# A change to a kernel

A Trainium2 kernel in Tile for eight cores. Each change is traced through the code before it is run; then its result is given, and at the end why.

## The inputs

From the reference program:

~~~python
D_MODEL = 1024
BATCH = 1
SEQ = 512
DEPTH = 1
CTX_LEN = 256
GRID_W = 64
ATTN_HEADS = 8
ATTN_KV_HEADS = 2
ATTN_GROUP = ATTN_HEADS // ATTN_KV_HEADS
HEAD_DIM = 128
ROPE_AXIS_DIM = HEAD_DIM // 2
ROPE_THETA = 10000.0
Q_BLOCK = 128
GDN_HEADS = 8
GDN_DK = 128
GDN_DV = 128
GDN_CHUNK = 64
SHORT_CONV = 3
D_FF = 2816
FFN_CONV = 3
NORM_EPS = 1e-6
ATTN_Q_W = ATTN_HEADS * HEAD_DIM
ATTN_KV_W = ATTN_KV_HEADS * HEAD_DIM
GDN_QK_W = GDN_HEADS * GDN_DK
GDN_V_W = GDN_HEADS * GDN_DV
GDN_CONV_W = 2 * GDN_QK_W + GDN_V_W
IN_SPLITS = (ATTN_KV_W, ATTN_KV_W, GDN_CONV_W, 2 * GDN_HEADS, 2 * GDN_HEADS, ATTN_Q_W, GDN_V_W, 2 * D_MODEL)
CTX_COLS = 2 * ATTN_KV_W + GDN_CONV_W + 4 * GDN_HEADS
IN_COLS = CTX_COLS + ATTN_Q_W + GDN_V_W + 2 * D_MODEL
kernel_name = 'hybrid_gqa_gdn_convffn_prefix_block'
_drawn_inputs = setup_float32
def setup_float32(seed: int = 0) -> dict:
    key = jax.random.key(0)
    ks = jax.random.split(key, 22)
    f32 = jnp.float32
    def dense(k, shape, fan_in, s=1.0):
        return s * (fan_in ** -0.5) * jax.random.normal(k, shape, f32)
    dt = jnp.exp(jax.random.uniform(ks[10], (DEPTH, 2, GDN_HEADS), f32,
                                    minval=math.log(1e-3), maxval=math.log(1e-1)))
    return {
        'x': jax.random.normal(ks[0], (BATCH, SEQ, D_MODEL), f32),
        'c': jax.random.normal(ks[1], (BATCH, D_MODEL), f32),
        'ctx': jax.random.normal(ks[2], (BATCH, CTX_LEN, D_MODEL), f32),
        'c_ctx': jax.random.normal(ks[3], (D_MODEL,), f32),
        'w_mod': dense(ks[4], (DEPTH, D_MODEL, 6 * D_MODEL), D_MODEL, 0.5),
        'b_mod': 0.02 * jax.random.normal(ks[5], (DEPTH, 6 * D_MODEL), f32),
        'w_in': dense(ks[6], (DEPTH, D_MODEL, IN_COLS), D_MODEL),
        'q_norm_w': 1.0 + 0.05 * jax.random.normal(ks[7], (DEPTH, HEAD_DIM), f32),
        'k_norm_w': 1.0 + 0.05 * jax.random.normal(ks[8], (DEPTH, HEAD_DIM), f32),
        'conv_qkv_w': dense(ks[9], (DEPTH, SHORT_CONV, GDN_CONV_W), SHORT_CONV),
        'a_log': jnp.log(jax.random.uniform(ks[11], (DEPTH, 2, GDN_HEADS), f32, minval=1.0, maxval=16.0)),
        'dt_bias': dt + jnp.log(-jnp.expm1(-dt)),
        'gdn_norm_w': 1.0 + 0.05 * jax.random.normal(ks[12], (DEPTH, GDN_DV), f32),
        'w_pa': dense(ks[13], (DEPTH, ATTN_Q_W, D_MODEL), ATTN_Q_W),
        'w_pd': dense(ks[14], (DEPTH, GDN_V_W, D_MODEL), GDN_V_W),
        'w_out': dense(ks[15], (DEPTH, D_MODEL, D_MODEL), D_MODEL),
        'w_up': dense(ks[16], (DEPTH, D_MODEL, 2 * D_FF), D_MODEL),
        'ffn_conv_w': dense(ks[17], (DEPTH, FFN_CONV, 2 * D_FF), FFN_CONV),
        'ffn_conv_b': 0.02 * jax.random.normal(ks[18], (DEPTH, 2 * D_FF), f32),
        'w_down': dense(ks[19], (DEPTH, D_FF, D_MODEL), D_FF),
        'final_norm_w': 1.0 + 0.05 * jax.random.normal(ks[20], (D_MODEL,), f32),
    }
def setup_float32(seed=0):
    import zlib
    import numpy as np
    out = dict(_drawn_inputs(seed))
    spreads = {}
    factors = {'ctx': 5.821,
     'c_ctx': 3.131,
     'b_mod': 2.933,
     'q_norm_w': 8.0,
     'k_norm_w': 8.0,
     'gdn_norm_w': 8.0,
     'ffn_conv_b': 8.0}
    for name, (base, spread) in spreads.items():
        noise = np.random.default_rng([zlib.crc32(name.encode()), seed]).standard_normal(out[name].shape)
        drawn = base * np.exp(spread * noise) if base else spread * noise
        out[name] = jnp.asarray(drawn.astype(out[name].dtype))
    for name, factor in factors.items():
        out[name] = (out[name] * factor).astype(out[name].dtype)
    return out
def setup_inputs():
    return {k: jnp.asarray(v).astype(jnp.bfloat16) for k, v in setup_float32(0).items()}
~~~

## The kernel

This version passes the check below. Parts that the changes do not touch are left out, as marked.

~~~python
import numpy as np
import ml_dtypes
import concourse.bass as bass
from concourse import mybir
BF = mybir.dt.bfloat16
F32 = mybir.dt.float32
ALU = mybir.AluOpType
ACTF = mybir.ActivationFunctionType
AX = mybir.AxisListType
GROUPS = [list(range(8))]
EPS = 1e-6
ARENA = 206 * 1024
def input_shard_spec():
    r = ("core_a", "core_b", "hbm")
    return {
        "a_log": (None, None, r),
        "dt_bias": (None, None, r),
        "w_down": (None, r, None),
    }
def _consts():
    i = np.arange(128)
    ident = np.eye(128)
    tri_f = (i[:, None] <= i[None, :]).astype(np.float64)
    tri_b = (i[:, None] >= i[None, :]).astype(np.float64)
    str_f = (i[:, None] > i[None, :]).astype(np.float64)
    str_b = (i[:, None] < i[None, :]).astype(np.float64)
    ones = np.ones((128, 128))
    blocks = [ident, ones, tri_f, tri_b, str_f, str_b]
    for d in range(2):
        col = (i % 2) == d
        tgt = i + (1 if d == 0 else -1)
        blocks.append(ident - ((i[None, :] == tgt[:, None]) & col[:, None]))
    for d in range(2):
        for lv in range(1, 7):
            b = 1 << lv
            cols = i[((i // b) % 2) == d]
            tgt = (cols // b) + (1 if d == 0 else -1)
            blocks.append((i[:, None] == cols[None, :]).astype(np.float64) - ((i[:, None] // b) == tgt[None, :]))
    cb = np.concatenate(blocks, axis=1).astype(ml_dtypes.bfloat16)
    pair = ((i[:, None] % 32) == (i[None, :] % 32)).astype(np.float32)
    n = 512
    rows = n // 64
    rid = np.repeat(np.arange(rows, dtype=np.float32), 64)
    cid = np.tile(np.arange(64, dtype=np.float32), rows)
    inv = (np.float32(10000.0) ** (-np.arange(0, 64, 2, dtype=np.float32) / np.float32(64))).astype(np.float32)
    ang = np.stack([rid[:, None] * inv, cid[:, None] * inv], axis=1)
    cos, sin = np.cos(ang), np.sin(ang)
    C = np.stack([cos, cos], axis=2).reshape(n, 128)
    S = np.stack([-sin, sin], axis=2).reshape(n, 128)
    C = C.reshape(4, 128, 128).transpose(1, 0, 2).reshape(128, 512)
    S = S.reshape(4, 128, 128).transpose(1, 0, 2).reshape(128, 512)
    cf = np.concatenate([pair, C, S], axis=1).astype(np.float32)
    return cb, cf
class Arena:
    def __init__(self, pool, size):
        self.pool, self.size, self.used, self.peak, self.where = pool, size, [], 0, {}
    def reserve(self, off, n, a, b):
        self.used.append((off, n, a, b, "reserved"))
    def tile(self, shape, dt, name, a, b, at=None, forced=False):
        n = int(np.prod(shape[1:])) * (4 if dt == F32 else 2)
        n = (n + 31) // 32 * 32
        busy = sorted((o, o + m) for o, m, x, y, _ in self.used if not (y < a or x > b))
        off = 0
        if at is not None:
            off = at
            assert forced or all(hi <= off or off + n <= lo for lo, hi in busy), (name, off, n)
        for lo, hi in busy if at is None else ():
            if off + n <= lo:
                break
            off = max(off, hi)
        assert off + n <= self.size, (name, n, off, a, b)
        self.used.append((off, n, a, b, name))
        self.peak = max(self.peak, off + n)
        self.where[name] = off
        return self.pool.tile(list(shape), dt, name=name, offset=off)
def kernel(tc, ins, outs):
    nc = tc.nc
    cb_np, cf_np = _consts()
    cb_d = nc.inline_tensor(cb_np, name="cbconst")
    cf_d = nc.inline_tensor(cf_np, name="cfconst")
    eye_d = nc.inline_tensor(np.eye(8).astype(ml_dtypes.bfloat16), name="eyeconst")
    x = ins["x"][0]
    ctx = ins["ctx"][0]
    w_in = ins["w_in"][0]
    w_mod = ins["w_mod"][0]
    w_up = ins["w_up"][0]
    out = outs[0][0]
    A = nc.scalar
    V = nc.vector
    G = nc.gpsimd
    S = nc.sync
    PE = nc.tensor
    pid = S.partition_id()
    vpid = V.partition_id()
    from contextlib import ExitStack
    with ExitStack() as es:
        sb = es.enter_context(tc.sbuf_pool(name="sb", bufs=1))
        es_p = ExitStack()
        PP = {}
        def pools():
            PP["s"] = es_p.enter_context(tc.psum_pool(name="ps", bufs=5))
            PP["f"] = es_p.enter_context(tc.psum_pool(name="pf", bufs=3))
# ... lines 103 to 105 left out
        def T(name, shape, dt=BF, st=None, to=None, at=None, forced=False):
            return ar.tile(shape, dt, name, st, st if to is None else to, at, forced)
        NOSYNC = mybir.DependencyInfo(mybir.DependencyClass.NoSync, mybir.DependencyReason.DATA)
        phase = {"pre": None, "cur": []}
        def table(name, after=None):
            pre = A.preload_act_table_set(name)
            if after is not None:
                tc.add_manual_dep(pre.ins, after.ins.name, NOSYNC, reason="act table order")
            for i_ in phase["cur"]:
                tc.add_manual_dep(pre.ins, i_.ins.name, NOSYNC, reason="act table order")
            phase["pre"], phase["cur"] = pre, [pre]
        def act(*a, **k):
            i_ = A.activation(*a, **k)
            tc.add_manual_dep(i_.ins, phase["pre"].ins.name, NOSYNC, reason="act table order")
            phase["cur"].append(i_)
            return i_
        SILU_SET, LNEXP, EXPT = "silu_and_others", "natural_log_exp_and_others", "exp_and_others"
        epsc = {}
        def eps_col(v):
            return epsc[v][:]
        def rpow(out_, in_):
            n = in_.shape[1]
            return G.tensor_tensor(out_, in_, eps_col(-0.5)[0:in_.shape[0]].to_broadcast([in_.shape[0], n]), ALU.pow)
        def chain(*ins_):
            for a_, b_ in zip(ins_, ins_[1:]):
                tc.add_manual_dep(b_.ins, a_.ins.name, NOSYNC, reason="engine order")
        def rsqrt(out_, in_, scale, eps, st):
            src = T(f"rsq{nc.next_id()}", [128, in_.shape[1]], F32, st, st + 1)
            return V.tensor_scalar(src[:], in_, scale, eps, ALU.mult, ALU.add), rpow(out_, src[:])
        def sigmoid_tile(out_, in_, tmp):
            act(tmp, in_, ACTF.Exp, scale=-1.0)
            act(tmp, tmp, ACTF.Ln, bias=eps_col(1.0))
            act(out_, tmp, ACTF.Exp, scale=-1.0)
        def PS(shape=(128, 512), dt=F32):
            return PP["s"].tile(list(shape), dt, name="psg", tag="psg")
        def PF(shape=(128, 512), dt=F32):
            return PP["f"].tile(list(shape), dt, name="psf", tag="psf")
        def warm(n, rhs, after):
            junk = PS()
            prev = after
            for _ in range(n):
                i_ = PE.matmul(junk[:, 0:rhs.shape[1]], ident, rhs, start=True, stop=True)
                chain(prev, i_)
                prev = i_
            return i_
        def a2a(dst, src, stream):
            with tc.collective(replica_groups=GROUPS, shared_outs=[dst], sems=1, stream=stream) as cc:
                (rv,) = cc.sems
                inc = cc.remote_dma_broadcast_einops(dst, src, remote_sem=rv, rearrange="R p S f -> S p R f")
                cc.wait_inc(rv, inc, acquire=[dst])
        def ag(dst, src, stream):
            with tc.collective(replica_groups=GROUPS, shared_outs=[dst], sems=1, stream=stream) as cc:
                (rv,) = cc.sems
                inc = cc.remote_dma_broadcast_einops(dst, src, remote_sem=rv, repeat="R p f -> S p R f")
                cc.wait_inc(rv, inc, acquire=[dst])
        rowsc = T("rowsc", [16, 128], BF, 0)
        A.dma_start(out=rowsc[0:8, :], in_=ins["c"][0].rearrange("(a f) -> a f", f=128))
        A.dma_start(out=rowsc[8:16, :], in_=ins["c_ctx"][:].rearrange("(a f) -> a f", f=128))
        cb = T("cb", [128, 256], BF, 0, 9)
        A.dma_start(out=cb[:], in_=cb_d[:, 0:256])
        xt = [T(f"xt{i}", [128, 1024], BF, 0) for i in range(6)]
        XORD = [2, 3, 4, 5, 0, 1]
        def xload(i):
            S.dma_start(out=xt[i][:], in_=ctx[128 * i:128 * i + 128, :] if i < 2 else x[128 * i - 256:128 * i - 128, :])
        for i in XORD[:2]:
            xload(i)
        wm1 = T("wm1", [128, 8, 256], BF, 0)
        S.dma_start(out=wm1[:], in_=w_mod[:, bass.ds(pid * 256, 256)].rearrange("(k p) c -> p k c", p=128))
        rowsb = T("rowsb", [48, 128], BF, 0)
        S.dma_start(out=rowsb[:], in_=ins["b_mod"][0].rearrange("(a f) -> a f", f=128))
        rowsw = T("rowsw", [9, 128], BF, 0)
        for j in range(3):
            S.dma_start(out=rowsw[3 * j:3 * j + 3, :],
                        in_=ins["conv_qkv_w"][0][:, bass.ds(pid * 128 + 1024 * j, 128)])
        for i in XORD[2:]:
            xload(i)
        def wload(name, off, to):
            t = T(name, [128, 8, 128], BF, 0, to)
            i_ = S.dma_start(out=t[:], in_=w_in[:, bass.ds(off, 128)].rearrange("(k p) c -> p k c", p=128))
            if name != "wgk":
                held(i_)
            return t
        wgk = wload("wgk", pid * 128 + 1536, 1)
        hold = []
        def held(i_):
            if hold:
                tc.add_manual_dep(i_.ins, hold[0].ins.name, NOSYNC, reason="load order")
            else:
                hold.append(i_)
            return i_
        wdb32 = T("wdb32", [128, 8, 32], BF, 0, 1)
        held(S.dma_start(out=wdb32[:], in_=w_in[:, 3584:3616].rearrange("(k p) c -> p k c", p=128)))
        oneh = T("oneh", [128, 8], BF, 0, 1)
        held(S.dma_start(out=oneh[:], in_=eye_d[bass.ds(pid, 1), :].partition_broadcast(128)))
        al = T("al", [128, 2], BF, 0, 2)
        held(S.dma_start(out=al[:], in_=ins["a_log"][0].rearrange("a b -> (a b)").partition_broadcast(128)))
        dtb = T("dtb", [128, 2], BF, 0, 2)
        held(S.dma_start(out=dtb[:], in_=ins["dt_bias"][0].rearrange("a b -> (a b)").partition_broadcast(128)))
        wgv = wload("wgv", pid * 128 + 2560, 1)
        cm = T("cm", [128, cb_np.shape[1] - 256], BF, 0, 4)
        held(S.dma_start(out=cm[:], in_=cb_d[:, 256:cb_np.shape[1]]))
        wgq = wload("wgq", pid * 128 + 512, 4)
        wz = wload("wz", pid * 128 + 4640, 4)
        kvh = pid // 4
        waq = wload("waq", pid * 128 + 3616, 4)
        wak = wload("wak", kvh * 128, 4)
        wav = wload("wav", kvh * 128 + 256, 4)
        pairt = T("pairt", [128, 128], F32, 0, 9)
        held(S.dma_start(out=pairt[:], in_=cf_d[:, 0:128]))
        ctabt = T("ctabt", [128, 512], F32, 0, 4)
        held(S.dma_start(out=ctabt[:], in_=cf_d[:, 128:640]))
        stabt = T("stabt", [128, 512], F32, 0, 4)
        held(S.dma_start(out=stabt[:], in_=cf_d[:, 640:1152]))
        qw = T("qw", [128, 128], BF, 0, 4)
        held(S.dma_start(out=qw[:], in_=ins["q_norm_w"][0].partition_broadcast(128)))
        kw = T("kw", [128, 128], BF, 0, 4)
        held(S.dma_start(out=kw[:], in_=ins["k_norm_w"][0].partition_broadcast(128)))
        gnw = T("gnw", [128, 128], BF, 0, 4)
        held(S.dma_start(out=gnw[:], in_=ins["gdn_norm_w"][0].partition_broadcast(128)))
        xs = T("xs", [64, 1024], BF, 0, 4)
        held(S.dma_start(out=xs[:], in_=x[bass.ds(pid * 64, 64), :]))
        wm2 = T("wm2", [128, 8, 512], BF, 0, 5)
        held(S.dma_start(out=wm2[:], in_=w_mod[:, bass.ds(pid * 512 + 2048, 512)].rearrange("(k p) c -> p k c", p=128)))
        rows2 = T("rows2", [8, 352], BF, 0, 6)
        FT = [(0, 128), (128, 128), (256, 96)]
        for gv in range(2):
            held(S.dma_start(out=rows2[4 * gv:4 * gv + 3, :], in_=ins["ffn_conv_w"][0][:, bass.ds(pid * 352 + 2816 * gv, 352)]))
            held(S.dma_start(out=rows2[4 * gv + 3:4 * gv + 4, :], in_=ins["ffn_conv_b"][0:1, bass.ds(pid * 352 + 2816 * gv, 352)]))
        fwb = T("fwb", [128, 256], BF, 0, 9)
        for h in range(4):
            held(S.dma_start(out=fwb[32 * h:32 * h + 32, :],
                        in_=ins["final_norm_w"][256 * h:256 * h + 256].partition_broadcast(32)))
        def bigload(name, src, a, b, at=None):
            t = T(name, [128, 8, 1024], BF, a, b, at)
            held(S.dma_start(out=t[:], in_=src.rearrange("(k p) c -> p k c", p=128)))
            return t
        ident = cb[:, 0:128]
        ones = cb[:, 128:256]
        tri = [cm[:, 0:128], cm[:, 128:256]]
        strict = [cm[:, 256:384], cm[:, 384:512]]
        mask0 = [cm[:, 512:640], cm[:, 640:768]]
        def lvmask(d, lv):
            o = 768 + (d * 6 + lv - 1) * 64
            return cm[:, o:o + 64]
        pair = pairt[:]
        ctab = ctabt[:]
        stab = stabt[:]
        for v in (EPS, 1.0, 128 * EPS, -0.5):
            t = T(f"eps{len(epsc)}", [128, 1], F32, 0, 9)
            V.memset(t[:], v)
# ... lines 256 to 261 left out
        for t, n in ((xkl, 512), (xvl, 512), (xql, 512), (xkc, 256), (xvc, 256)):
            G.memset(t[:, 0:1], 0.0)
            G.memset(t[:, n + 1:n + 2], 0.0)
        def transp(out_ap, in_ap):
            return PE.transpose(out_ap, in_ap, ident)
        table(LNEXP)
# ... lines 268 to 283 left out
        SYNC = mybir.DependencyInfo(mybir.DependencyClass.Sync, mybir.DependencyReason.DATA)
        tc.add_manual_dep(hold[0].ins, m1s_w.ins.name, SYNC, reason="the modulation gather goes first")
# ... lines 286 to 304 left out
        for n_, i in enumerate(XORD):
# ... lines 306 to 333 left out
        hT = T("hT", [128, 8, 768], BF, 0, 4)
# ... lines 335 to 364 left out
        def proj_col(w, tok0, n, P=PS):
            t = P((128, n))
            for k in range(8):
                PE.matmul(t[:], w[:, k, :], hT[:, k, tok0:tok0 + n], start=(k == 0), stop=(k == 7))
            return t
# ... lines 370 to 380 left out
        for i_ in (V.tensor_copy(dtf[:], dtb[:]), V.tensor_copy(alf[:], al[:])):
            tc.add_manual_dep(i_.ins, ht_w.ins.name, NOSYNC, reason="after the modulation")
# ... lines 383 to 396 left out
        HALF = [[0, 1, 2], [3, 4, 5]]
        table(EXPT)
        def conv_tok(xl, xc, j0, chunks, P=PS):
            t = P((128, len(chunks), 128))
            for n_, c in enumerate(chunks):
                src, o = (xc, c * 128) if c < 2 else (xl, (c - 2) * 128)
                for j in range(3):
                    PE.matmul(t[:, n_, :], src[:, o + j:o + j + 128], dg[:, j0 + j, :], start=(j == 0), stop=(j == 2))
            return t
# ... lines 406 to 414 left out
        tnh = T("tnh", [128, 6, 128], F32, 1)
        def silu_conv(dst, xl, xc, j0, chunks, P=PS):
            y = conv_tok(xl, xc, j0, chunks, P)
            a, b = chunks[0], chunks[-1] + 1
            act(tnh[:, a:b, :], y[:], ACTF.Tanh)
            V.scalar_tensor_tensor(dst[:, a:b, :], tnh[:, a:b, :], 1.0, y[:], ALU.add, ALU.mult)
# ... lines 421 to 437 left out
        HALF = [[0, 1, 2], [3, 4, 5]]
# ... lines 439 to 465 left out
        STR = [(0, 0), (1, 0), (0, 3), (1, 3)]
        def half(ap, lv, sel):
            return ap.rearrange("p (m two b) -> p m two b", two=2, b=1 << lv)[:, :, sel, :]
        def halfu(ap, lv, sel):
            return ap.rearrange("p u (m two b) -> p u m two b", two=2, b=1 << lv)[:, :, :, sel, :]
        TB = [T(f"TB{s}", [128, 2, 3, 128], BF, 2, 4) for s in range(4)]
        Tm = [TB[s][:, 0, :, :] for s in range(4)]
        TT = [TB[s][:, 1, :, :] for s in range(4)]
        def TTc(d, c):
            return TT[d + 2 * (c // 3)][:, c % 3, :]
        def both(s, lv, sc):
            ap = TB[s][:]
            b = 1 << lv
            return bass.AP(ap.tensor, ap.offset + sc * b,
                           [list(ap.ap[0]), [384 + (1 - 2 * sc) * b, 2], [2 * b, 192 // b], [1, b]])
        ATI = [T(f"ATI{s}", [128, 3, 128], BF, 2, 3) for s in range(4)]
# ... lines 482 to 491 left out
        Q = [PS((128, 2, 3, 64)) for s in range(4)]
# ... lines 493 to 536 left out
        g_v2 = G.tensor_tensor(v2[:], vv[:], nk[:].unsqueeze(2).to_broadcast([128, 6, 128]), ALU.mult)
# ... lines 538 to 564 left out
        UW = [T(f"UW{d}", [128, 6, 256], BF, 4, 5) for d in range(2)]
        ORD = [[0, 1, 2, 3, 4, 5], [1, 0, 5, 4, 3, 2]]
        for pr in range(3):
            for d in range(2):
# ... lines 569 to 573 left out
                for n_, c in enumerate(cs):
                    if d == 0 and pr < 2:
                        V.tensor_scalar(UW[d][:, c, :], xp[:, n_, :], brk[:, d, c:c + 1], None, ALU.mult)
                    else:
                        A.mul(UW[d][:, c, :], xp[:, n_, :], brk[:, d, c:c + 1])
        MT = [T(f"MT{d}", [128, 6, 128], BF, 4) for d in range(2)]
        st = [[None] * 6 for _ in range(2)]
        mps = []
        for d in range(2):
            mp = PS((128, 4, 128))
            mps.append(mp)
            for n_ in range(4):
                c = ORD[d][1 + n_]
                PE.matmul(mp[:, n_, :], UW[d][:, c, 128:256], kd[d][:, c, :], start=True, stop=True)
        for n_ in range(4):
            for d in range(2):
                c = ORD[d][1 + n_]
                V.scalar_tensor_tensor(MT[d][:, c, :], ident, gl[:, d, c:c + 1], mps[d][:, n_, :], ALU.mult, ALU.subtract)
        for step in range(5):
            for d in range(2):
                c = ORD[d][step]
                sp_ = PS((128, 128))
                PE.matmul(sp_[:], kd[d][:, c, :], UW[d][:, c, 0:128], start=True, stop=(step == 0))
                if step > 0:
                    PE.matmul(sp_[:], MT[d][:, c, :], st[d][step][:], start=False, stop=True)
                s_new = T(f"st{d}_{step + 1}", [128, 128], BF, 4, 5)
                A.copy(s_new[:], sp_[:])
                st[d][step + 1] = s_new
        Qp = [T(f"Qp{d}", [128, 512], BF, 4, 5) for d in range(2)]
        for d in range(2):
            qp = PS()
            for l in range(4):
                PE.matmul(qp[:, 128 * l:128 * l + 128], UW[d][:, 2 + l, 128:256], pT[d][:, 128 * l:128 * l + 128], start=True, stop=True)
            V.tensor_tensor(Qp[d][:], qE[d][:], qp[:], ALU.subtract)
        def proj_tok(w, i, po):
            for k in range(8):
                PE.matmul(po, hT[:, k, 128 * i:128 * i + 128], w[:, k, :], start=(k == 0), stop=(k == 7))
        wgate = [bigload(f"wgate{g}", w_in[:, 5664 + 1024 * g:6688 + 1024 * g], 1, 4 + g) for g in range(2)]
        wpa = bigload("wpa", ins["w_pa"][0], 3, 6)
        wpd = bigload("wpd", ins["w_pd"][0], 4, 6)
        fa = T("fa", [128, 4, 128], F32, 3, 5)
        fb = T("fb", [128, 4, 128], F32, 3, 5)
        fc = T("fc", [128, 4, 128], F32, 3, 5)
        flat = lambda t: t[:].rearrange("p a b -> p (a b)")
        def rope(xn, a_, b_, o_):
            g_ = G.tensor_tensor(a_[:], xn[:], ctab.rearrange("p (l f) -> p l f", l=4), ALU.mult)
            for h in range(2):
                V.tensor_tensor(b_[:].rearrange("p l (a h f) -> p (l a) h f", a=2, h=2)[:, :, h, :],
                                xn[:].rearrange("p l (a h f) -> p (l a) h f", a=2, h=2)[:, :, 1 - h, :],
                                stab.rearrange("p (l a h f) -> p (l a) h f", l=4, a=2, h=2)[:, :, h, :], ALU.mult)
            V.tensor_tensor(o_[:], a_[:], b_[:], ALU.add)
            return g_
        def raw_gain(po, n, dst, w, ss):
            V.tensor_tensor(dst[:], po[:], w[:].unsqueeze(1).to_broadcast([128, n, 128]), ALU.mult)
            for a in range(n):
                A.activation(sqa[:, 0:128], po[:, a, :], ACTF.Square, accum_out=ss[:, a:a + 1])
        kps = PF((128, 4, 128))
        for l in range(4):
            proj_tok(wak, 2 + l, kps[:, l, :])
        kn = T("kn", [128, 4, 128], F32, 3, 5)
        kss = T("akss", [128, 6], F32, 3, 5)
        rkk = T("akr", [128, 6], F32, 3, 5)
        raw_gain(kps, 4, kn, kw, kss[:, 2:6])
        g_rope = rope(kn, fa, fc, kn)
        av = T("av", [128, 6, 128], BF, 3, 5)
        for g in range(2):
            vp = PF((128, 3, 128))
            for n_ in range(3):
                proj_tok(wav, 3 * g + n_, vp[:, n_, :])
            A.copy(av[:, 3 * g:3 * g + 3, :], vp[:])
        kcp = PF((128, 2, 128))
        for l in range(2):
            proj_tok(wak, l, kcp[:, l, :])
        knc = T("knc", [128, 2, 128], F32, 3, 5)
        raw_gain(kcp, 2, knc, kw, kss[:, 0:2])
        _, g_rkk = rsqrt(rkk[:], kss[:], 1.0 / 128, EPS, 3)
        kr = T("ako", [128, 6, 128], BF, 3, 5)
        for a in range(6):
            A.mul(kr[:, a, :], knc[:, a, :] if a < 2 else kn[:, a - 2, :], rkk[:, a:a + 1])
        qpz = PF((128, 4, 128))
        for l in range(4):
            proj_tok(waq, 2 + l, qpz[:, l, :])
        qss2 = T("aqss", [128, 4], F32, 3, 5)
        nrq = T("nrq", [128, 4], F32, 3, 5)
        rq = T("rq", [128, 4], F32, 3, 5)
        raw_gain(qpz, 4, fb, qw, qss2)
        qr = T("aqo", [128, 4, 128], BF, 3, 5)
        g_ropq = rope(fb, fa, fc, qr)
        _, g_rq = rsqrt(rq[:], qss2[:], 1.0, 128 * EPS, 3)
        V.tensor_scalar(nrq[:], rq[:], -1.0, None, ALU.mult)
        chain(g_rope, g_rkk, g_ropq, g_v2)
        fz = T("fz", [128, 4, 128], F32, 3, 5)
        gz = T("gz", [128, 4, 128], BF, 3, 6)
        zp = PF((128, 4, 128))
        for l in range(4):
            proj_tok(wz, 2 + l, zp[:, l, :])
        act(fz[:], zp[:], ACTF.Tanh, scale=0.5)
        V.scalar_tensor_tensor(fz[:], fz[:], 1.0, zp[:], ALU.add, ALU.mult)
        G.tensor_tensor(gz[:], fz[:], gnw[:].unsqueeze(1).to_broadcast([128, 4, 128]), ALU.mult)
        akT = T("akT", [128, 6, 128], BF, 3, 5)
        tp = PF((128, 6, 128), BF)
        for l in range(6):
            transp(tp[:, l, :], kr[:, l, :])
        V.tensor_copy(akT[:], tp[:])
        tp = PF((128, 4, 128), BF)
        for l in range(4):
            transp(tp[:, l, :], qr[:, l, :])
        aqT = T("aqT", [128, 4, 128], BF, 3, 5)
        V.tensor_copy(aqT[:], tp[:])
        tp = PF((128, 8, 64), BF)
        for k in range(8):
            xs_mm = PE.transpose(tp[:, k, :], xs[:, 128 * k:128 * k + 128], ident[0:64, 0:64])
        xsT = T("xsT", [128, 8, 64], BF, 3, 6)
        V.tensor_copy(xsT[:], tp[:])
        hsT = T("hsT", [128, 8, 64], BF, 3, 5)
        V.tensor_copy(hsT[:], hT[:, :, bass.ds(vpid * 64 + 256, 64)])
        def merge_mm(po, m0, n, w, rhs, o=0):
            for m in range(n):
                for k in range(8):
                    i_ = PE.matmul(po[:, m + o, :], w[:, k, 128 * (m0 + m):128 * (m0 + m) + 128], rhs[:, k, :],
                                   start=(k == 0), stop=(k == 7))
            return i_
        g0p = PF((128, 8, 64))
        merge_mm(g0p, 0, 8, wgate[0], hsT)
        gt0 = T("gt0", [128, 8, 64], F32, 3, 6)
        g0_w = act(gt0[:], g0p[:], ACTF.Tanh, scale=0.5)
        PTt = T("PTt", [128, 6, 512], BF, 5)
        akf = akT[:].rearrange("p c f -> p (c f)")
        es_p.close()
        es_a = ExitStack()
        p2 = es_a.enter_context(tc.psum_pool(name="p2", bufs=2))
        p1 = es_a.enter_context(tc.psum_pool(name="p1", bufs=3))
        pc_ = es_a.enter_context(tc.psum_pool(name="pc", bufs=1))
        def P1(shape, dt=F32):
            return p1.tile(list(shape), dt, name="p1", tag="p1")
        gt_ = [gt0]
        def gate(g, t):
            gt = T(f"gt{g}", [128, 8, 64], F32, 3, 6)
            av_o.append(act(gt[:], t[:], ACTF.Tanh, scale=0.5))
            gt_.append(gt)
# ... lines 714 to 718 left out
        aoT = T("aoT", [128, 512], BF, 5)
        rb = T("rb", [128, 512], F32, 5)
        dv, av_o, pe = [], [], []
        ts = [slice(128 * l, 128 * l + 128) for l in range(4)]
        col = lambda l, j: smx[:, 4 * l + j:4 * l + j + 1]
        scp = [None] * 4
        def rbp(l):
            return scp[2 + l % 2][:, l // 2, 384:512]
        def scores(l):
            sc_ = p2.tile([128, 2, 512], F32, name="p2", tag="p2")
            scp[l] = sc_
            for g in range(2):
                pe.append(PE.matmul(sc_[:, g, 0:384], aqT[:, l, :], akf[:, 384 * g:384 * g + 384], start=True, stop=True))
            dv.append(V.tensor_reduce(col(l, 0), sc_[:, :, 0:384], AX.XY, ALU.max))
            dv.append(V.tensor_scalar(col(l, 1), col(l, 0), nrq[:, l:l + 1], None, ALU.mult))
            av_o.append(act(pms[l][:].rearrange("p (g f) -> p g f", g=2), sc_[:, :, 0:384], ACTF.Exp,
                            bias=col(l, 1), scale=rq[:, l:l + 1], accum_out=col(l, 2)))
        def turned(l):
            tp = P1((128, 6, 128), BF)
            for c in range(6):
                pe.append(PE.transpose(tp[:, c, :], pms[l][:, 128 * c:128 * c + 128], ident))
            return tp
        def inverse(l):
            dv.append(V.reciprocal(col(l, 3), col(l, 2)))
            G.tensor_tensor(dgf[:, l, :], ident, col(l, 3).to_broadcast([128, 128]), ALU.mult)
        def spread(l):
            pe.append(PE.matmul(rbp(l), onef[:], dgf[:, l, :], start=True, stop=True))
        def values(l):
            for c in range(6):
                pe.append(PE.matmul(aop[:, ts[l]], av[:, c, :], PTt[:, c, ts[l]], start=(c == 0), stop=(c == 5)))
        def result(l, eng, lst):
            lst.append(eng(rb[:, ts[l]], rbp(l)))
            dv.append(V.tensor_tensor(aoT[:, ts[l]], aop[:, ts[l]], rb[:, ts[l]], ALU.mult))
        scores(0)
        scores(1)
        op = pc_.tile([128, 4, 128], F32, name="pco", tag="pco")
        for l in range(4):
            c = 2 + l
            for d in range(2):
                op_mm = PE.matmul(op[:, l, :], pT[d][:, 128 * l:128 * l + 128], UW[d][:, c, 0:128], start=(d == 0), stop=False)
            for d in range(2):
                op_mm = PE.matmul(op[:, l, :], Qp[d][:, 128 * l:128 * l + 128], st[d][ORD[d].index(c)][:], start=False, stop=(d == 1))
        pe.append(op_mm)
        sso = T("sso", [128, 4], F32, 4, 5)
        fo = T("fo", [128, 4], F32, 4, 5)
        for l in range(4):
            av_o.append(A.activation(sqa[:, 0:128], op[:, l, :], ACTF.Square, accum_out=sso[:, l:l + 1]))
        g1p = P1((128, 8, 64))
        pe.append(merge_mm(g1p, 0, 4, wgate[1], hsT))
        inverse(0)
        scores(2)
        x_ = av_o.pop()
        tp0 = turned(0)
        av_o.append(A.copy(PTt[:, :, ts[0]], tp0[:]))
        av_o.append(x_)
        inverse(1)
        dv.append(V.tensor_tensor(fo[:], sso[:], e3[:], ALU.add))
        dv.append(V.tensor_scalar(fo[:], fo[:], 4.0 / 128, None, ALU.mult))
        rpow(fo[:], fo[:])
        scores(3)
        tp1 = turned(1)
        dv.append(V.tensor_copy(PTt[:, :, ts[1]], tp1[:]))
        pe.append(merge_mm(g1p, 4, 4, wgate[1], hsT, 4))
        inverse(2)
        m2_ps = P1((128, 4))
        for j in range(4):
            for k in range(8):
                pe.append(PE.matmul(m2_ps[:, j:j + 1], wm2[:, k, 128 * j:128 * j + 128], cT[:, k:k + 1], start=(k == 0), stop=(k == 7)))
        m2s = T("m2s", [128, 4], F32, 3, 5)
        m2s_w = V.tensor_copy(m2s[:], m2_ps[:])
        dv.append(m2s_w)
        m2a = T("m2a", [128, 8, 4], F32, 3, 5)
        ag(m2a[:], m2s[:], "m2")
        go = T("go", [128, 4, 128], BF, 4, 5)
        for l in range(4):
            dv.append(V.scalar_tensor_tensor(go[:, l, :], op[:, l, :], fo[:, l:l + 1], gz[:, l, :], ALU.mult, ALU.mult))
        aop = pc_.tile([128, 512], F32, name="pco", tag="pco")
        tp2 = turned(2)
        dv.append(V.tensor_copy(PTt[:, :, ts[2]], tp2[:]))
        inverse(3)
        tp3 = turned(3)
        av_o.append(A.copy(PTt[:, 0:3, ts[3]], tp3[:, 0:3, :]))
        dv.append(V.tensor_copy(PTt[:, 3:6, ts[3]], tp3[:, 3:6, :]))
        values(0)
        values(1)
        spread(0)
        spread(2)
        spread(1)
        values(2)
        spread(3)
        values(3)
        tp = P1((128, 4, 128), BF)
        for l in range(4):
            pe.append(transp(tp[:, l, :], go[:, l, :]))
        goT = T("goT", [128, 512], BF, 4, 5)
        goT_w = V.tensor_copy(goT[:], tp[:].rearrange("p a b -> p (a b)"))
        dv.append(goT_w)
        gall = T("gall", [128, 8, 64], BF, 4, 6, ar.where["Y0"], True)
        a2a(gall[:], goT[:].rearrange("p (s f) -> p s f", s=8), "gdn")
        rbv = rb[:].rearrange("p (j e f) -> p e j f", j=2, e=2)
        for e_ in range(2):
            av_o.append(A.copy(rbv[:, e_], scp[2 + e_][:, :, 384:512]))
        dv.append(V.tensor_tensor(aoT[:], aop[:], rb[:], ALU.mult))
        gate(1, g1p)
        ao_w = dv[-1]
        pt_w = av_o[-1]
        chain(*dv)
        chain(*av_o)
        chain(*pe)
        wo = T("wo", [128, 8, 1024], BF, 5, 6, ar.where["wgate0"])
        wo_l = S.dma_start(out=wo[:], in_=ins["w_out"][0].rearrange("(k p) c -> p k c", p=128))
        tc.add_manual_dep(wo_l.ins, g0_w.ins.name, SYNC, reason="the gather goes first")
        wup = []
        for gv in range(2):
            t = T(f"wup{gv}", [128, 8, 352], BF, 6, 7, ar.where["wgate1"] + 5632 * gv)
            wu_l = S.dma_start(out=t[:], in_=w_up[:, bass.ds(pid * 352 + 2816 * gv, 352)].rearrange("(k p) c -> p k c", p=128))
            wup.append(t)
            tc.add_manual_dep(wu_l.ins, ao_w.ins.name, SYNC, reason="the exchange goes first")
        wdn = T("wdn", [128, 3, 1024], BF, 5, 8)
        wd = ins["w_down"][0]
        wdn_l = S.dma_start(out=wdn[:, 0:2, :], in_=wd[0:256, :].rearrange("(k p) c -> p k c", p=128))
        S.dma_start(out=wdn[0:96, 2, :], in_=wd[256:352, :])
        mod2 = T("mod2", [128, 32], F32, 3, 8)
        V.tensor_tensor(mod2[:], m2a[:].rearrange("p r j -> p (r j)"), smT[:, 16:48], ALU.add)
        V.tensor_scalar(mod2[:, 16:24], mod2[:, 16:24], 1.0, None, ALU.add)
        V.tensor_scalar(mod2[:, 0:8], mod2[:, 0:8], 0.5, None, ALU.mult)
        es_a.close()
        pools()
        aall = T("aall", [128, 8, 64], BF, 3, 6)
        a2a(aall[:], aoT[:].rearrange("p (s f) -> p s f", s=8), "att")
        ydp = PS((128, 8, 64))
        merge_mm(ydp, 0, 8, wpd, gall)
        yd = T("yd", [128, 8, 64], F32, 5, 6)
        V.scalar_tensor_tensor(yd[:], gt_[1][:], 1.0, ydp[:], ALU.add, ALU.mult)
        ya = T("ya", [128, 8, 64], F32, 5, 6)
        for g in range(2):
            yap = PF((128, 4, 64))
            mm = merge_mm(yap, 4 * g, 4, wpa, aall)
            V.scalar_tensor_tensor(ya[:, 4 * g:4 * g + 4, :], gt_[0][:, 4 * g:4 * g + 4, :], 1.0, yap[:], ALU.add, ALU.mult)
        yy = T("yy", [128, 8, 64], BF, 6)
        for g in range(2):
            V.tensor_tensor(yy[:, 4 * g:4 * g + 4, :], yd[:, 4 * g:4 * g + 4, :], ya[:, 4 * g:4 * g + 4, :], ALU.add)
        table(LNEXP, pt_w)
        x1 = T("x1", [128, 8, 64], F32, 6)
        x1q = T("x1q", [128, 8, 64], BF, 6)
        for g in range(2):
            wop = PS((128, 4, 64))
            merge_mm(wop, 4 * g, 4, wo, yy)
            for n_ in range(4):
                m = 4 * g + n_
                V.scalar_tensor_tensor(x1[:, m, :], wop[:, n_, :], mod2[:, m:m + 1], xsT[:, m, :], ALU.mult, ALU.add)
            A.activation(x1q[:, 4 * g:4 * g + 4, :], x1[:, 4 * g:4 * g + 4, :], ACTF.Square)
        ssp = PS((128, 64))
        for m in range(8):
            ss_mm = PE.matmul(ssp[:], ones, x1q[:, m, :], start=(m == 0), stop=(m == 7))
        rr = T("rr", [128, 64], F32, 6)
        act(rr[:], ssp[:], ACTF.Ln, scale=1.0 / 1024, bias=eps_col(EPS))
        act(rr[:], rr[:], ACTF.Exp, scale=-0.5)
        xr = T("xr", [128, 8, 64], F32, 6)
# ... lines 878 to 880 left out
        for g in range(2):
            V.tensor_tensor(xr[:, 4 * g:4 * g + 4, :], x1[:, 4 * g:4 * g + 4, :], rr[:].unsqueeze(1).to_broadcast([128, 4, 64]), ALU.mult)
            for m in range(4 * g, 4 * g + 4):
                if m % 2 == 0:
                    V.tensor_scalar(h2s[:, m, :], xr[:, m, :], mod2[:, 16 + m:17 + m], mod2[:, 8 + m:9 + m], ALU.mult, ALU.add)
                else:
                    act(h2s[:, m, :], xr[:, m, :], ACTF.Identity, bias=mod2[:, 8 + m:9 + m], scale=mod2[:, 16 + m:17 + m])
        for pc in range(2):
            x1v = x1[:, :, 32 * pc:32 * pc + 32].rearrange("p (a b) t -> p b a t", b=2)
            V.tensor_copy(x1h[:, pc], x1v)
            V.tensor_tensor(x1l[:, pc], x1v, x1h[:, pc], ALU.subtract)
        h2 = [T(f"h2{g}", [128, 8, 256], BF, 4, 7, ar.where["Y0"] + 1024 + 4096 * g, True) for g in range(2)]
        for g in range(2):
            ag(h2[g][:], h2s[:, 4 * g:4 * g + 4, :].rearrange("p k t -> p (k t)"), f"h2{g}")
# ... lines 895 to 926 left out
        dst = []
# ... lines 928 to 968 left out
~~~

## The check

Each version is built for the chip and then run in the instruction-level simulator with its race detector on. The run must end, and the outputs must be finite and agree with the reference within bounds. A version can fail by a data race, a semaphore race, a deadlock, NaN or inf, wrong values, a read of memory that it has not written, or a refusal by the build. The simulator fills memory that was never written with NaN and refuses most reads of bytes that still belong to an earlier tile. Tile gives a tile its slot at its first write; tiles of one tag take their slots in the order in which the code first writes them, while other ready work may be reordered; a deadlock over slots is found when the kernel is built. The race detector takes semaphore waits and drains, with what follows from them, as order. Queue order serves between TensorE's matmuls and transposes, except in the row-tile case below; on another engine it does not order a compute instruction's write after an earlier compute instruction's read, whatever the distance. It also counts as data races, when nothing orders them, two engines on one PSUM bank and 32-partition quadrant, reads included; two matmuls from different row tiles of one tiling mode into one bank and quadrant; and two Pool instructions in which different Q7 cores both read or both write the same 16 partitions, the cores being counted from each operand's start partition. A wait on an engine's compute instruction covers its earlier compute instructions. Most reads of SBUF or PSUM bytes last written under another tensor's name are refused, padding included.

## Change 1, to the kernel above

~~~diff
--- before.py
+++ after.py
@@ -49,8 +49,10 @@
     S = np.stack([-sin, sin], axis=2).reshape(n, 128)
     C = C.reshape(4, 128, 128).transpose(1, 0, 2).reshape(128, 512)
     S = S.reshape(4, 128, 128).transpose(1, 0, 2).reshape(128, 512)
+    kt = np.concatenate([np.stack([cos, cos], axis=2).reshape(n, 128), np.stack([-sin, sin], axis=2).reshape(n, 128)], axis=1)
+    kt = np.concatenate([np.tile(np.concatenate([np.ones(128), np.zeros(128)]), (256, 1)), kt], axis=0).astype(np.float32)
     cf = np.concatenate([pair, C, S], axis=1).astype(np.float32)
-    return cb, cf
+    return cb, cf, kt
 class Arena:
     def __init__(self, pool, size):
         self.pool, self.size, self.used, self.peak, self.where = pool, size, [], 0, {}
@@ -75,7 +77,8 @@
         return self.pool.tile(list(shape), dt, name=name, offset=off)
 def kernel(tc, ins, outs):
     nc = tc.nc
-    cb_np, cf_np = _consts()
+    cb_np, cf_np, kt_np = _consts()
+    kt_d = nc.inline_tensor(kt_np, name="ktconst")
     cb_d = nc.inline_tensor(cb_np, name="cbconst")
     cf_d = nc.inline_tensor(cf_np, name="cfconst")
     eye_d = nc.inline_tensor(np.eye(8).astype(ml_dtypes.bfloat16), name="eyeconst")
@@ -206,10 +209,11 @@
         held(S.dma_start(out=cm[:], in_=cb_d[:, 256:cb_np.shape[1]]))
         wgq = wload("wgq", pid * 128 + 512, 4)
         wz = wload("wz", pid * 128 + 4640, 4)
-        kvh = pid // 4
         waq = wload("waq", pid * 128 + 3616, 4)
-        wak = wload("wak", kvh * 128, 4)
-        wav = wload("wav", kvh * 128 + 256, 4)
+        wkv = T("wkv", [128, 8, 512], BF, 0, 3)
+        held(S.dma_start(out=wkv[:], in_=w_in[:, 0:512].rearrange("(k p) c -> p k c", p=128)))
+        ktab = T("ktab", [128, 256], F32, 0, 3)
+        held(S.dma_start(out=ktab[:], in_=kt_d[bass.ds(((pid * 6) // 8) * 128, 128), :]))
         pairt = T("pairt", [128, 128], F32, 0, 9)
         held(S.dma_start(out=pairt[:], in_=cf_d[:, 0:128]))
         ctabt = T("ctabt", [128, 512], F32, 0, 4)
@@ -624,32 +628,39 @@
             V.tensor_tensor(o_[:], a_[:], b_[:], ALU.add)
             return g_
         def raw_gain(po, n, dst, w, ss):
-            V.tensor_tensor(dst[:], po[:], w[:].unsqueeze(1).to_broadcast([128, n, 128]), ALU.mult)
+            V.tensor_tensor(dst[:], po if po.shape[1] == 2 else po[:], w[:].unsqueeze(1).to_broadcast([128, n, 128]), ALU.mult)
             for a in range(n):
                 A.activation(sqa[:, 0:128], po[:, a, :], ACTF.Square, accum_out=ss[:, a:a + 1])
-        kps = PF((128, 4, 128))
-        for l in range(4):
-            proj_tok(wak, 2 + l, kps[:, l, :])
-        kn = T("kn", [128, 4, 128], F32, 3, 5)
-        kss = T("akss", [128, 6], F32, 3, 5)
-        rkk = T("akr", [128, 6], F32, 3, 5)
-        raw_gain(kps, 4, kn, kw, kss[:, 2:6])
-        g_rope = rope(kn, fa, fc, kn)
-        av = T("av", [128, 6, 128], BF, 3, 5)
+        hkv = T("hkv", [128, 8, 128], BF, 3)
+        V.tensor_copy(hkv[:], hT[:, :, bass.ds(((vpid * 6) // 8) * 128, 128)])
+        kvp = PF((128, 4, 128))
+        for k in range(8):
+            PE.matmul(kvp[:].rearrange("p a f -> p (a f)"), hkv[:, k, :], wkv[:, k, :], start=(k == 0), stop=(k == 7))
+        kvs = T("kvs", [128, 8, 2, 128], BF, 3, 4)
+        kvall = T("kvall", [128, 8, 256], BF, 3, 5)
+        kn = T("kn", [128, 2, 128], F32, 3)
+        kss = T("akss", [128, 2], F32, 3)
+        rkk = T("akr", [128, 2], F32, 3)
+        raw_gain(kvp[:, 0:2, :], 2, kn, kw, kss)
         for g in range(2):
-            vp = PF((128, 3, 128))
-            for n_ in range(3):
-                proj_tok(wav, 3 * g + n_, vp[:, n_, :])
-            A.copy(av[:, 3 * g:3 * g + 3, :], vp[:])
-        kcp = PF((128, 2, 128))
+            A.copy(kvs[:, 4 * g:4 * g + 4, 1, :], kvp[:, 2 + g, :].unsqueeze(1).to_broadcast([128, 4, 128]))
+        _, g_rkk = rsqrt(rkk[:], kss[:], 1.0 / 128, EPS, 3)
+        g_rope = G.tensor_tensor(fa[:, 0:2, :], kn[:], ktab[:, 0:128].unsqueeze(1).to_broadcast([128, 2, 128]), ALU.mult)
+        for h in range(2):
+            for l in range(2):
+                V.tensor_tensor(fc[:, l, :].rearrange("p (a h f) -> p a h f", a=2, h=2)[:, :, h, :],
+                                kn[:, l, :].rearrange("p (a h f) -> p a h f", a=2, h=2)[:, :, 1 - h, :],
+                                ktab[:, 128:256].rearrange("p (a h f) -> p a h f", a=2, h=2)[:, :, h, :], ALU.mult)
+        V.tensor_tensor(kn[:], fa[:, 0:2, :], fc[:, 0:2, :], ALU.add)
+        kr = T("ako", [128, 2, 128], BF, 3)
+        for a in range(2):
+            A.mul(kr[:, a, :], kn[:, a, :], rkk[:, a:a + 1])
+        tp = PF((128, 2, 128), BF)
         for l in range(2):
-            proj_tok(wak, l, kcp[:, l, :])
-        knc = T("knc", [128, 2, 128], F32, 3, 5)
-        raw_gain(kcp, 2, knc, kw, kss[:, 0:2])
-        _, g_rkk = rsqrt(rkk[:], kss[:], 1.0 / 128, EPS, 3)
-        kr = T("ako", [128, 6, 128], BF, 3, 5)
-        for a in range(6):
-            A.mul(kr[:, a, :], knc[:, a, :] if a < 2 else kn[:, a - 2, :], rkk[:, a:a + 1])
+            transp(tp[:, l, :], kr[:, l, :])
+        for g in range(2):
+            V.tensor_copy(kvs[:, 4 * g:4 * g + 4, 0, :], tp[:, g, :].unsqueeze(1).to_broadcast([128, 4, 128]))
+        a2a(kvall[:], kvs[:].rearrange("p s w f -> p s (w f)"), "kv")
         qpz = PF((128, 4, 128))
         for l in range(4):
             proj_tok(waq, 2 + l, qpz[:, l, :])
@@ -661,7 +672,7 @@
         g_ropq = rope(fb, fa, fc, qr)
         _, g_rq = rsqrt(rq[:], qss2[:], 1.0, 128 * EPS, 3)
         V.tensor_scalar(nrq[:], rq[:], -1.0, None, ALU.mult)
-        chain(g_rope, g_rkk, g_ropq, g_v2)
+        chain(g_rkk, g_rope, g_ropq, g_v2)
         fz = T("fz", [128, 4, 128], F32, 3, 5)
         gz = T("gz", [128, 4, 128], BF, 3, 6)
         zp = PF((128, 4, 128))
@@ -670,11 +681,6 @@
         act(fz[:], zp[:], ACTF.Tanh, scale=0.5)
         V.scalar_tensor_tensor(fz[:], fz[:], 1.0, zp[:], ALU.add, ALU.mult)
         G.tensor_tensor(gz[:], fz[:], gnw[:].unsqueeze(1).to_broadcast([128, 4, 128]), ALU.mult)
-        akT = T("akT", [128, 6, 128], BF, 3, 5)
-        tp = PF((128, 6, 128), BF)
-        for l in range(6):
-            transp(tp[:, l, :], kr[:, l, :])
-        V.tensor_copy(akT[:], tp[:])
         tp = PF((128, 4, 128), BF)
         for l in range(4):
             transp(tp[:, l, :], qr[:, l, :])
@@ -698,7 +704,6 @@
         gt0 = T("gt0", [128, 8, 64], F32, 3, 6)
         g0_w = act(gt0[:], g0p[:], ACTF.Tanh, scale=0.5)
         PTt = T("PTt", [128, 6, 512], BF, 5)
-        akf = akT[:].rearrange("p c f -> p (c f)")
         es_p.close()
         es_a = ExitStack()
         p2 = es_a.enter_context(tc.psum_pool(name="p2", bufs=2))
@@ -728,7 +733,7 @@
             sc_ = p2.tile([128, 2, 512], F32, name="p2", tag="p2")
             scp[l] = sc_
             for g in range(2):
-                pe.append(PE.matmul(sc_[:, g, 0:384], aqT[:, l, :], akf[:, 384 * g:384 * g + 384], start=True, stop=True))
+                pe.append(PE.matmul(sc_[:, g, 0:384].rearrange("p (c f) -> p c f", c=3), aqT[:, l, :], kvall[:, 4 * g + 1:4 * g + 4, 0:128], start=True, stop=True))
             dv.append(V.tensor_reduce(col(l, 0), sc_[:, :, 0:384], AX.XY, ALU.max))
             dv.append(V.tensor_scalar(col(l, 1), col(l, 0), nrq[:, l:l + 1], None, ALU.mult))
             av_o.append(act(pms[l][:].rearrange("p (g f) -> p g f", g=2), sc_[:, :, 0:384], ACTF.Exp,
@@ -745,7 +750,7 @@
             pe.append(PE.matmul(rbp(l), onef[:], dgf[:, l, :], start=True, stop=True))
         def values(l):
             for c in range(6):
-                pe.append(PE.matmul(aop[:, ts[l]], av[:, c, :], PTt[:, c, ts[l]], start=(c == 0), stop=(c == 5)))
+                pe.append(PE.matmul(aop[:, ts[l]], kvall[:, c + 1 + c // 3, 128:256], PTt[:, c, ts[l]], start=(c == 0), stop=(c == 5)))
         def result(l, eng, lst):
             lst.append(eng(rb[:, ts[l]], rbp(l)))
             dv.append(V.tensor_tensor(aoT[:, ts[l]], aop[:, ts[l]], rb[:, ts[l]], ALU.mult))
@@ -796,17 +801,10 @@
         tp2 = turned(2)
         dv.append(V.tensor_copy(PTt[:, :, ts[2]], tp2[:]))
         inverse(3)
+        gate(1, g1p)
         tp3 = turned(3)
         av_o.append(A.copy(PTt[:, 0:3, ts[3]], tp3[:, 0:3, :]))
         dv.append(V.tensor_copy(PTt[:, 3:6, ts[3]], tp3[:, 3:6, :]))
-        values(0)
-        values(1)
-        spread(0)
-        spread(2)
-        spread(1)
-        values(2)
-        spread(3)
-        values(3)
         tp = P1((128, 4, 128), BF)
         for l in range(4):
             pe.append(transp(tp[:, l, :], go[:, l, :]))
@@ -815,11 +813,18 @@
         dv.append(goT_w)
         gall = T("gall", [128, 8, 64], BF, 4, 6, ar.where["Y0"], True)
         a2a(gall[:], goT[:].rearrange("p (s f) -> p s f", s=8), "gdn")
+        spread(0)
+        spread(2)
+        values(0)
+        values(1)
+        spread(1)
+        values(2)
+        spread(3)
+        values(3)
         rbv = rb[:].rearrange("p (j e f) -> p e j f", j=2, e=2)
         for e_ in range(2):
             av_o.append(A.copy(rbv[:, e_], scp[2 + e_][:, :, 384:512]))
         dv.append(V.tensor_tensor(aoT[:], aop[:], rb[:], ALU.mult))
-        gate(1, g1p)
         ao_w = dv[-1]
         pt_w = av_o[-1]
         chain(*dv)
~~~

### Trace

1. Hunks in order.
 - `_consts` returns `kt` as well, [768, 256] float32: 256 rows of ones and zeros, then 512 rows of cos and sin. It becomes `kt_d`.
 - Loads: `wak` and `wav` (2048 B per partition each, stages 0..4) go. `wkv` (8192 B, 0..3) and `ktab` (1024 B, 0..3) come.
 - K/V part: each core projects one 128-token chunk for both kv heads, ropes K, transposes it, fills `kvs` [128,8,2,128], and `a2a` delivers `kvall` [128,8,256].
 - The Pool chain swaps `g_rkk` and `g_rope`.
 - `akT`, `akf` and a six-block transpose go; `scores` and `values` read `kvall`.
 - `gate(1, g1p)` moves before `turned(3)`; the values and spreads move after the "gdn" exchange, in a new order.

2. Does every chunk arrive, in the slots that are read? `((pid*6)//8)` for pid 0..7 gives 0,0,1,2,3,3,4,5. `scores` reads `kvall[:, 4*g+1:4*g+4, 0:128]`: slots 1,2,3 hold chunks 0,1,2, and slots 5,6,7 hold 3,4,5. `values` uses `c + 1 + c // 3`: c=0 gives 1, c=2 gives 3, c=3 gives 5, c=5 gives 7. Score block c and value block c name the same chunk; the duplicates in slots 0 and 4 are never read.

3. Does each receiver get its own head? `w_in[:, 0:512]` holds K0, K1, V0, V1, so `kvp[:, 0:2]` is K and `kvp[:, 2+g]` is V of head g. Loop g=0 fills `kvs[:, 0:4]`, g=1 fills `kvs[:, 4:8]`. The removed `kvh = pid // 4` maps cores 0..3 to head 0 and 4..7 to head 1, the same split. All 8 × 2 × 128 columns of `kvs` are written before `a2a`, whose pattern "R p S f -> S p R f" fits [128,8,256] on both sides.

4. Operand forms. K is transposed to [feature, token], so `aqT` and `kvall[..., 0:128]` contract over features. V stays [token, feature], so `kvall[..., 128:256]` as stationary with `PTt` contracts over tokens. The score output viewed as (3,128) is 384 fp32 in one bank. `kvp` is 512 fp32, exactly one bank, which is the limit the Trainium skill's PSUM page sets for a matmul.

5. K arithmetic. `kt` rows follow token order: context first, where cos 1 and sin 0 leave K as it is, then image rows built with the same stacks as C and S. Chunk 5 reads rows 640..767, the last legal ones. `hkv` takes the same 128-token slice of `hT`, ending at 768. Gain, squares, rope and the final `A.mul` by `rkk` match the old product; `kss` is now two columns, both written by the two Square accumulations.

6. The odd `po if po.shape[1] == 2 else po[:]`: K passes an access pattern with size 2, Q passes the tile with size 4 and takes `po[:]`. Both forms index as `po[:, a, :]`. No illegal operand shows: Pool touches only SBUF tiles, such as `fa`, `kn`, `ktab`, and PSUM is read by V and A. In `V.tensor_tensor(dst, po, w)` only one input is in PSUM. Copies with a broadcast source only repeat reads.

7. Reuse of `fa` and `fc`: K uses blocks 0..1, then `rope(fb, fa, fc, qr)` rewrites them. The V add `kn = fa + fc` precedes in code, so Tile orders `g_ropq` behind it. The chain `g_rkk, g_rope, g_ropq, g_v2` agrees with these data needs: `g_rkk` needs only squares, `g_rope` needs the gain product. No cycle there.

8. Can short lifetimes collide? `hkv`, `kn`, `kss`, `rkk` and `kr` live in stage 3 only, and `wkv`, `ktab` end at 3, while `UW` (4,5), `MT` (4), `Qp` (4,5) come earlier in the code. The arena may therefore put a stage-4 tile on those bytes. If `UW` held them first, `hkv` would wait for the last matmul that reads `UW`: a cycle if that matmul, or `UW` itself, waits for the K part.

9. What forces the time order? `g_v2` is chained behind `g_ropq`. `g_ropq` writes `fa` after the K add has read it, and that add follows the `ktab` products, the `kn` gain, `kvp`, `hkv` and the `wkv` matmuls. If the left-out lines feed `UW` from `v2`, then `wkv`, `ktab` and `hkv` are finished before `UW` is written. The reads of `kn` and `rkk` by `A.mul`, and `kr`, are not covered by that chain, though they become ready while Q is still being projected. The lines that build `xp` and the arena's resulting offsets are not printed, so the cycle is possible, not shown.

10. Space. Stage 3 gains 5120 B from the loads and about 4096 B from the exchange; the total cannot be formed. `wo` and `wup` use `at=` at the places of `wgate0` and `wgate1` under an assert, and `PTt`, `aoT`, `rb` (stage 5) are placed before `wo`; a shifted layout could trip it. Offsets cannot be derived from the printed lines.

11. PSUM slots after the move. `p1` has three buffers for `g1p`, tp0, tp1, `m2_ps`, tp2, tp3 and the `go` transpose. `gate` in `av_o` follows Exp3 and needs the second `merge_mm`, which is earlier in `pe` than `turned(2)`. Freeing `g1p` earlier only loosens the slots.

12. `aop` shares the single `pco` buffer with `op`. Its first write is `values(0)`, after the `go` products read `op` and after the `go` transposes in `pe`; `dv` holds those products before the `PTt2` copy. No wait is turned round. `spread(0)` and `spread(2)` write banks of `scp[2]` after Exp2; Tile orders them by bank, and `dgf` comes from `inverse(0)` and `inverse(2)`, both earlier. `rbv` copies follow all four spreads.

13. Activation tables: the gate's Tanh still lies in the EXPT phase through `act`, so `table(LNEXP)` follows it through `phase["cur"]`. `pt_w` is now an `rbv` copy, later on ACT.

14. The new exchange: `kvs` is only read after its fills, and `cc.wait_inc(... acquire=[dst])` stands before the readers of `kvall`. Stream "kv" has its own semaphore. Nothing here is a transposing DMA, so the Trainium skill's hang rule for transposes beside remote writes does not arise.

15. Weighing: indices, heads, layouts and orders all close. Left open are a slot deadlock from the stage-3 lifetimes, first, and the arena assert, second; neither follows from printed lines. The riskiest new access is the read of `kvall` in `scores`, closed by `a2a(kvall[:], ...)` with its acquire. The forecast is that the version passes.

Verdict before the run: it passes the check (chance of passing: 63 in 100).

### Result

The version deadlocked.

~~~text
concourse.bass_interp.DeadlockException: Deadlock detected!
Tile hkv_1147 (needed by I-1148, InstTensorCopy from kernel.py::635) is waiting for a slot of tag 'offset=165664 bytes=2048 bufs=1 align_bytes=32' of pool 'sb' (bufs=1); live tiles on the bytes of that tag's free slots: wpd_1142.
Tile wdn_1644 (needed by I-1645, InstDMACopy from kernel.py::844) is waiting for a slot of tag 'offset=24384 bytes=6144 bufs=1 align_bytes=32' of pool 'sb' (bufs=1); live tiles on the bytes of that tag's free slots: waq_150, wz_148.
If tiles on the same bytes must be live at the same time, give one of them other bytes, for example with offset= or a larger ring window.
Core 0, ins I-973, InstTensorTensor from kernel.py::541 deadlocked waiting for instruction I-1233, InstTensorTensor from kernel.py::623 to start in instruction I-973
Core 0, ins I-1013, InstMatmult from kernel.py::576 deadlocked waiting for instruction I-973, InstTensorTensor from kernel.py::541 to complete in instruction I-1013
Core 0, ins I-1014, InstMatmult from kernel.py::577 deadlocked waiting for instruction I-1013, InstMatmult from kernel.py::576 to start in instruction I-1014
Core 0, ins I-1015, InstMatmult from kernel.py::576 deadlocked waiting for instruction I-973, InstTensorTensor from kernel.py::541 to complete in instruction I-1015
Core 0, ins I-1015, InstMatmult from kernel.py::576 deadlocked waiting for instruction I-1013, InstMatmult from kernel.py::576 to start in instruction I-1015
Core 0, ins I-1015, InstMatmult from kernel.py::576 deadlocked waiting for instruction I-1014, InstMatmult from kernel.py::577 to start in instruction I-1015
Core 0, ins I-1016, InstMatmult from kernel.py::577 deadlocked waiting for instruction I-1013, InstMatmult from kernel.py::576 to start in instruction I-1016
Core 0, ins I-1016, InstMatmult from kernel.py::577 deadlocked waiting for instruction I-1014, InstMatmult from kernel.py::577 to start in instruction I-1016
[cut]
~~~

## Trying a fix

Step 8 found the fault, with `wpd` in place of `UW`: `hkv_1147`, stage 3 only, waits at offset 165664 for `wpd_1142`, stages 4..6, loaded earlier in the code. I-973 waiting for I-1233 is `g_v2` behind `g_ropq`. `kn`, `kss`, `rkk` and `kr` share the slip.

~~~diff
--- before.py
+++ after.py
@@ -632,5 +632,5 @@
             for a in range(n):
                 A.activation(sqa[:, 0:128], po[:, a, :], ACTF.Square, accum_out=ss[:, a:a + 1])
-        hkv = T("hkv", [128, 8, 128], BF, 3)
+        hkv = T("hkv", [128, 8, 128], BF, 3, 4)
         V.tensor_copy(hkv[:], hT[:, :, bass.ds(((vpid * 6) // 8) * 128, 128)])
         kvp = PF((128, 4, 128))
@@ -639,7 +639,7 @@
         kvs = T("kvs", [128, 8, 2, 128], BF, 3, 4)
         kvall = T("kvall", [128, 8, 256], BF, 3, 5)
-        kn = T("kn", [128, 2, 128], F32, 3)
-        kss = T("akss", [128, 2], F32, 3)
-        rkk = T("akr", [128, 2], F32, 3)
+        kn = T("kn", [128, 2, 128], F32, 3, 4)
+        kss = T("akss", [128, 2], F32, 3, 4)
+        rkk = T("akr", [128, 2], F32, 3, 4)
         raw_gain(kvp[:, 0:2, :], 2, kn, kw, kss)
         for g in range(2):
@@ -653,5 +653,5 @@
                                 ktab[:, 128:256].rearrange("p (a h f) -> p a h f", a=2, h=2)[:, :, h, :], ALU.mult)
         V.tensor_tensor(kn[:], fa[:, 0:2, :], fc[:, 0:2, :], ALU.add)
-        kr = T("ako", [128, 2, 128], BF, 3)
+        kr = T("ako", [128, 2, 128], BF, 3, 4)
         for a in range(2):
             A.mul(kr[:, a, :], kn[:, a, :], rkk[:, a:a + 1])
~~~

With stages 3..4 the arena places all five tiles clear of `wpd`, `UW`, `MT` and `Qp`, so K no longer waits for a later phase. Stage 4 carries at most 3648 more bytes, no more in total than the removed K and V tiles took. Shifted offsets might still trip an assert, and a stage-4 tile may lie on `wkv` or `ktab`, but it then waits only for K, which can finish. A pass is likelier than not. Chance of passing: 72 in 100.

The patched version was refused by the build.

~~~text
AssertionError: ('aall', 1024, 210720, 3, 6)
~~~

### A second try, on top of the first

The first cause is neither refuted nor proved: the build stopped before any deadlock test, and the patch fell short on space. The assert in `Arena.tile` prints name, size, offset and stages: `aall`, 1024 B, 210720, 3..6. 210720 + 1024 = 211744, and `ARENA` is 210944, so 800 B are missing. Change 1 built. The first try took 2048 + 1024 + 32 + 32 + 512 = 3648 B out of stage-3 gaps and asked for them in stage 4 too, likely pushing later tiles up. The five tiles need bytes off `wpd` that cost nothing. `kvall` supplies 4096 B: it is received only after them in the code, and each core finishes them without any peer's K/V data. So `kvs` and `kvall` are placed first, and the five lie inside `kvall`, as `gall` lies on `Y0`.

~~~diff
--- before.py
+++ after.py
@@ -632,14 +632,15 @@
             for a in range(n):
                 A.activation(sqa[:, 0:128], po[:, a, :], ACTF.Square, accum_out=ss[:, a:a + 1])
-        hkv = T("hkv", [128, 8, 128], BF, 3, 4)
+        kvs = T("kvs", [128, 8, 2, 128], BF, 3, 4)
+        kvall = T("kvall", [128, 8, 256], BF, 3, 5)
+        kvo = ar.where["kvall"]
+        hkv = T("hkv", [128, 8, 128], BF, 3, 4, kvo, True)
         V.tensor_copy(hkv[:], hT[:, :, bass.ds(((vpid * 6) // 8) * 128, 128)])
         kvp = PF((128, 4, 128))
         for k in range(8):
             PE.matmul(kvp[:].rearrange("p a f -> p (a f)"), hkv[:, k, :], wkv[:, k, :], start=(k == 0), stop=(k == 7))
-        kvs = T("kvs", [128, 8, 2, 128], BF, 3, 4)
-        kvall = T("kvall", [128, 8, 256], BF, 3, 5)
-        kn = T("kn", [128, 2, 128], F32, 3, 4)
-        kss = T("akss", [128, 2], F32, 3, 4)
-        rkk = T("akr", [128, 2], F32, 3, 4)
+        kn = T("kn", [128, 2, 128], F32, 3, 4, kvo + 2048, True)
+        kss = T("akss", [128, 2], F32, 3, 4, kvo + 3584, True)
+        rkk = T("akr", [128, 2], F32, 3, 4, kvo + 3616, True)
         raw_gain(kvp[:, 0:2, :], 2, kn, kw, kss)
         for g in range(2):
@@ -653,5 +654,5 @@
                                 ktab[:, 128:256].rearrange("p (a h f) -> p a h f", a=2, h=2)[:, :, h, :], ALU.mult)
         V.tensor_tensor(kn[:], fa[:, 0:2, :], fc[:, 0:2, :], ALU.add)
-        kr = T("ako", [128, 2, 128], BF, 3, 4)
+        kr = T("ako", [128, 2, 128], BF, 3, 4, kvo + 3072, True)
         for a in range(2):
             A.mul(kr[:, a, :], kn[:, a, :], rkk[:, a:a + 1])
~~~

The five tiles end at byte 3648 of 4096, disjoint, and add nothing to any stage, so `aall` should fit as it did with change 1 alone. `kvall` waits for their last reads, all before its exchange, and no K step waits for `kvall` or `wpd`. `kvall` is then wholly rewritten before `scores`. Left are a first-fit shift and a second deadlock or race that the first hid. A pass is likelier than not. Chance of passing: 73 in 100.

The patched version passed the check.

The pass bears out both causes: the five tiles, now inside `kvall`, no longer wait for `wpd`, and `aall` fits. The patch cures the fault, though it was not run on a chip. It gives up only early receipt into `kvall`, which must wait for them. "Change 1 built" is false: it passed the arena's asserts and the build then stopped at the deadlock. "Likely pushing later tiles up" guesses at unprinted offsets. Whether `kn`, `kss`, `rkk` and `kr` needed moving was not tested alone.

## Why change 1 failed

The test `y < a or x > b` in `Arena.tile` compares stages, not the order in the code. Offset reuse is safe only where the earlier writer's last use can come without the new tile. Before the change the K tiles, such as `kn`, carried `3, 5`, which kept them off `wpd`. The second fault's rule is the size assert, `off + n <= self.size`: a longer lifetime costs bytes in every stage it adds, and bytes free overall need not be one hole.

On a chip. The build stops while the instructions are being ordered, so no program exists and nothing reaches a chip.

The trace in hindsight. Step 8 raised the right mechanism, but listed only "`UW` (4,5), `MT` (4), `Qp` (4,5)" as the stage-4 tiles earlier in the code. It missed the `st` tiles (4,5) and, decisively, `wpd`, stage 4..6, printed just before `fa`. Step 9 then tested the suspicion on `UW` alone, through Pool order and `v2`. That argument holds for `wkv` and `ktab`, which are written before `UW` in the code, but it is turned round for `hkv`: of tiles placed by offset that overlap, Tile keeps the first writes in program order, so an `hkv` on the bytes of `UW` would wait for the last use of `UW`, while `UW` waits for K through `v2`. The feed from `v2` would close a cycle, not exclude one. Nor does the argument say anything of `wpd`, whose load reads DRAM and takes nothing from `v2`. Listing the tiles written above `hkv` whose first stage exceeds 3, then following the last reader of each, reaches `merge_mm(ydp, 0, 8, wpd, gall)` and the cycle.

Step 15 says "orders all close", though steps 8 and 9 had left one open.

Step 10 was right to worry about space, but at another place: the assert on `at=` for `wo` and `wup` did not fire with change 1, while the size assert fired for `aall` in the first try. The `UW` cycle of step 8 is excluded in the patched version, since the five tiles lie in `kvall`, whose `3, 5` meets `UW`'s stage 4.

To carry over. When a new tile in such a stage-based arena is given a lifetime that ends before a tile written earlier in the code begins, check every such earlier tile, loads without data inputs included, and ask whether its last reader depends on the new tile. When the cure is a longer lifetime, count the bytes of every stage it adds, or reuse those of a tile written later.
